# A change to a kernel

A Trainium2 kernel in raw Bass. Each change is traced through the code before it is run; then its result is given, and at the end why.

## The inputs

From the reference program:

~~~python
D_MODEL = 1024
BATCH = 1
SEQ = 256
DEPTH = 2
CTX_LEN = 256
GRID_W = 64
N_EVEN = (DEPTH + 1) // 2
N_ODD = DEPTH // 2
EPS = 1e-6
CONV_W = 3
SSD_HEADS = 8
SSD_HEAD_DIM = 64
SSD_INNER = SSD_HEADS * SSD_HEAD_DIM
SSD_GROUPS = 2
SSD_STATE = 64
SSD_CHUNK = 128
SSD_CONV_DIM = SSD_INNER + 2 * SSD_GROUPS * SSD_STATE
ATT_Q_HEADS = 8
ATT_KV_HEADS = 2
ATT_HEAD_DIM = 64
ATT_BLOCK = 128
WINDOW = 128
ROPE_THETA = 10000.0
ML_HEADS = 8
ML_QK_DIM = 64
ML_V_DIM = 128
ML_CHUNK = 128
ML_INNER = ML_HEADS * ML_V_DIM
ML_QKV = 2 * ML_HEADS * ML_QK_DIM + ML_INNER
N_EXPERTS = 16
N_GROUPS = 4
TOPK_GROUP = 1
TOP_K = 2
D_EXPERT = 512
EVEN_SIZES = (SSD_INNER, SSD_CONV_DIM, 2 * SSD_HEADS, ATT_Q_HEADS * ATT_HEAD_DIM, ATT_KV_HEADS * ATT_HEAD_DIM, ATT_KV_HEADS * ATT_HEAD_DIM)
EVEN_IN = sum(EVEN_SIZES)
EVEN_MIX = SSD_INNER + ATT_Q_HEADS * ATT_HEAD_DIM
ODD_SIZES = (ML_QKV, ML_INNER, 2 * ML_HEADS, 2 * ML_HEADS)
ODD_IN = sum(ODD_SIZES)
~~~

The reference program's inputs, by name, type and shape:

~~~text
x: float32 [1, 256, 1024]
c: float32 [1, 1024]
ctx: float32 [1, 256, 1024]
c_ctx: float32 [1024]
router_w: float32 [1024, 16]
router_b: float32 [16]
norm_mix: float32 [2, 1024]
norm_ffn: float32 [2, 1024]
w_mod: float32 [2, 1024, 6144]
b_mod: float32 [2, 6144]
ev_w_in: float32 [1, 1024, 2064]
ev_conv_w: float32 [1, 3, 768]
ev_conv_b: float32 [1, 768]
ev_dt_bias: float32 [1, 2, 8]
ev_a_log: float32 [1, 2, 8]
ev_d_skip: float32 [1, 8]
ev_ssd_norm: float32 [1, 512]
ev_q_norm: float32 [1, 64]
ev_k_norm: float32 [1, 64]
ev_sink: float32 [1, 8]
ev_w_out: float32 [1, 1024, 1024]
od_w_in: float32 [1, 1024, 3104]
od_conv_w: float32 [1, 3, 2048]
od_conv_b: float32 [1, 2048]
od_igate_b: float32 [1, 2, 8]
od_fgate_b: float32 [1, 2, 8]
od_head_norm: float32 [1, 1024]
od_w_out: float32 [1, 1024, 1024]
moe_w1: float32 [2, 16, 1024, 512]
moe_w3: float32 [2, 16, 1024, 512]
moe_w2: float32 [2, 16, 512, 1024]
~~~

## The kernel

This version passes the check below. Parts that the changes do not touch are left out, as marked.

~~~python
import concourse.bass as bass
from concourse import mybir
from concourse.alu_op_type import AluOpType as ALU
import numpy as np
F32 = mybir.dt.float32
BF16 = mybir.dt.bfloat16
U32 = mybir.dt.uint32
ACT = mybir.ActivationFunctionType
AX = mybir.AxisListType
P = 128
D = 1024
KD = D // P
NT = 4
TOK = NT * P
STREAM = 256
H = 8
DIR1 = 32
ROWS = DIR1 + H
PARTS = 2 * DIR1 + H
# ... lines 20 to 24 left out
QKV = 768
OD_CONV = 2048
OD_GATES = 3072
DV = 128
VA = DV + 1
# ... lines 30 to 34 left out
NSLOT = 4
# ... lines 36 to 40 left out
def tile_of(step, d):
    return step if d == 0 else (1, 0, 3, 2)[step]
def hybrid_program(nc, x, c, ctx, c_ctx, router_w, router_b, norm_mix, norm_ffn, w_mod, b_mod,
# ... lines 44 to 48 left out
    def S(name):
        if name not in sems:
            sems[name] = nc.alloc_semaphore(name)
        return sems[name]
    def counter():
        seen = {}
        def more(name, k=1):
# ... lines 56 to 62 left out
    cf = sb("cf", [P, const_f.shape[1]])
# ... lines 64 to 68 left out
    modrow = sb("modrow", [P, 512])
    mcol = sb("mcol", [P, 2, 48, 2])
# ... lines 71 to 76 left out
    hnorm = sb("hnorm", [P, D])
# ... lines 78 to 92 left out
    ident = cf[:, 0:P]
    eiota = cf[:, 128:144]
    edesc = cf[:, 144:160]
    tokid = cf[:, 160:164]
    ones = cf[:, 164:164 + P]
    cosb = cf[:, 292:292 + 128].rearrange("p (t n) -> p t n", t=2)
# ... lines 99 to 105 stand in the diff
    upper = cb[:, 2 * P:3 * P]
    decmask = [cb[:, 384 + 512 * d:384 + 512 * (d + 1)] for d in range(2)]
    iotab = cb[:, 2432:2432 + P]
    headsel = cb[0:PARTS, 2560 + 6 * NT:2560 + 6 * NT + H]
# ... lines 110 to 114 left out
    def view(at, shape, dt=F32):
        n = int(np.prod(shape))
        assert at + n <= AREA, (at + n, AREA)
        v = arena[:, at:at + n]
        names = "abcd"[:len(shape)]
        if len(shape) == 1:
            return v
        return v.rearrange(f"p ({' '.join(names)}) -> p {' '.join(names)}", **dict(zip(names, shape)))
# ... lines 123 to 125 left out
    xbcT = view(8192, [6, TOK])
# ... lines 127 to 129 left out
    btok = view(18432, [NT, P])
    cbT = view(18944, [2, NT, P])
    sq = view(19968, [4, TOK])
    tq = view(22016, [4, TOK])
    cq = view(24064, [NT, 4, ROWS])
    catT = hT
    grow_out = [view(7168, [D]), view(6144, [D])]
    grow_comb = [view(17408, [D]), view(18432, [D])]
# ... lines 138 to 146 stand in the diff
    eb = view(21504 + 160, [4, ROWS])
    qT = view(4096, [4, TOK])
    kT2 = view(6144, [2, TOK])
    kdup = view(7168, [NT, 4, 64])
# ... lines 151 to 158 left out
    psum = nc.alloc_psum_tensor("psum", [P, 8, 512], F32)
    def bank(b, n=512):
        return psum[:, b, 0:n]
# ... lines 162 to 168 left out
    FIRST = 4
# ... lines 170 to 202 left out
    pe_more, act_more, dve_more, pool_more, sp_more = (counter() for _ in range(5))
    pe, act, dve, pool, sp = nc.tensor, nc.scalar, nc.vector, nc.gpsimd, nc.sync
    def dve_step(ins):
        ins.then_inc(S("dve_step"), 1)
        dve.wait_ge(*dve_more("dve_step"))
    def act_step(ins):
        ins.then_inc(S("act_step"), 1)
        act.wait_ge(*act_more("act_step"))
    def pool_step(ins):
        ins.then_inc(S("pool_step"), 1)
# ... lines 213 to 249 left out
    def act_setup():
        act.wait_ge(*act_more("cols_ready"))
        act.activation(stat2[:, 0, 0:16], colsa[:, 32:48], ACT.Exp, scale=-1.0).then_inc(S("c_exp"), 1)
    def act_setup_rest():
        act.wait_ge(S("params"), PARAMS_IN)
        act.activation(rowpar[:, 4:5], rowpar[:, 1:2], ACT.Exp).then_inc(S("c_exp"), 1)
    def pe_setup():
        pe.wait_ge(S("first_params"), 16 * len(FIRST_PARAMS))
        pe.transpose(psum[:, 0, 0:16], rc[0:16, :], ident[0:16, 0:16]).then_inc(S("cols_full"), 1)
# ... lines 259 to 279 left out
    def dve_setup_rest():
# ... lines 281 to 287 left out
        dve_step(dve.tensor_scalar(rowpar[:, 4:5], rowpar[:, 4:5], -1.0, None, ALU.mult))
        dve_step(dve.tensor_scalar(qkw[:, 1:8, :], qkw[:, 0:1, :].broadcast_to([P, 7, 64]), 1.0, None, ALU.mult))
        dve_step(dve.tensor_scalar(qkw[:, 9, :], qkw[:, 8, :], 1.0, None, ALU.mult))
# ... lines 291 to 298 stand in the diff
            j = 32 * (k % 4)
            mm = pe.matmul(psum[j:j + 32, 7, :], spad[:, k, :], w[:, k, :], start=k < 4, stop=k >= 4)
# ... lines 301 to 308 stand in the diff
        pe_mod_cols(m)
    def act_mod(m):
        act.wait_ge(*act_more("mod_full"))
        if m > 0:
            act.wait_ge(*act_more("modcol_full"))
        act.activation(modrow[:], bank(7), ACT.Copy).then_inc(S("modrow_ready"), 1)
# ... lines 315 to 322 stand in the diff
        v2 = bcol[:, :, MODC * l + a:MODC * l + b]
        for s_ in range(2):
            dve.tensor_tensor(v[:, :, :, s_], v[:, :, :, s_], v2, ALU.add).then_inc(S("mod_done"), 1)
# ... lines 326 to 373 left out
    def act_evac_ht(l, which, tiles, k):
        act.wait_ge(*act_more("ht_full", 1 if k == 0 else 2))
        for dst, src, a, b in ht_halves(l, which, tiles, k):
            last = act.activation(dst, src, ACT.Identity, bias=b, scale=a)
        last.then_inc(S("ht_act"), 1)
# ... lines 379 to 387 left out
    def dve_norm_rows(l, which, tiles):
        dve.wait_ge(S("acol_ready"), ACOL_AFTER[l, which])
        for k in range(1, KD, 2):
            dve.wait_ge(*dve_more("ht_full", 2))
            for dst, src, a, b in ht_halves(l, which, tiles, k):
                last = dve.tensor_scalar(dst, src, a, b, ALU.mult, ALU.add)
            last.then_inc(S("ht_dve"), 1)
# ... lines 395 to 416 left out
    def pe_in_even():
        done, at = [], None
        for i, (kind, b, who) in enumerate(IN_EVEN):
# ... lines 420 to 422 left out
            bk = i % 6
            pos = EV0 + {"xbc": b // 4, "dt": 1, "kv": 2, "q": 3, "z": 4}[kind]
            if pos != at:
                weights_here(pos)
                at = pos
# ... lines 428 to 442 left out
    def act_in_even(*kinds):
        for i, (kind, b, who) in enumerate(IN_EVEN):
# ... lines 445 to 448 left out
            if kind == "xbc":
                ins = act.activation(raw[:, b, :, 1:STREAM + 1], src.rearrange("p (s n) -> p s n", s=2), ACT.Copy)
            elif kind == "kv":
                ins = act.activation(qkv[:, b, 512:QKV], src[:, 0:256], ACT.Copy)
            elif kind == "q":
                ins = act.activation(qkv[:, b, 0:512], src, ACT.Copy)
            else:
                ins = act.activation(zs[:, b, :], src, ACT.Silu)
            ins.then_inc(S("in_act"), 1)
    def act_conv():
        for b in range(6):
            act.wait_ge(*act_more("conv_ready"))
            act.activation(xbcT[:, b, :], xbcT[:, b, :], ACT.Silu).then_inc(S("conv_done"), 1)
    def dve_conv(dst, src, wcol, bcol):
        dst = dst.rearrange("p (s n) -> p s n", s=src.shape[1])
# ... lines 464 to 467 left out
    def dve_in_even():
# ... lines 469 to 481 left out
        for d in range(2):
            a = slice(DIR1 * d, DIR1 * d + H)
            last = dve.tensor_tensor(sq[a, 0, :], sq[a, 0, :], gtmp[a, :], ALU.add)
            dve_step(last) if d == 0 else last.then_inc(S("in_dve"), 1)
    qn = view(16384, [10, 64])
    def dve_qk_norm():
# ... lines 488 to 494 left out
        for t in range(NT):
            qk = qk_of(t)
# ... lines 497 to 522 left out
    def act_log1p_exp(e):
        act.wait_ge(*act_more("row_dve"))
        act.activation(e, e, ACT.Exp, scale=-1.0).then_inc(S("row_act"), 1)
# ... lines 526 to 530 left out
    def dve_true_order(dst, src, nq):
        dve_step(dve.tensor_copy(dst[0:DIR1, 0:nq, :], src[0:DIR1, 0:nq, :]))
        for q in range(nq):
            last = dve.tensor_copy(dst[DIR1:ROWS, q, :].rearrange("p (s n) -> p s n", s=2),
                                   src[DIR1:ROWS, q, :].rearrange("p (s n) -> p s n", s=2)[:, :, ::-1])
            dve_step(last) if q < nq - 1 else last.then_inc(S("tq_ready"), 1)
# ... lines 537 to 541 left out
    def pool_split(i, a, b, rest, parts):
        pool.wait_ge(S("dg_ready"), 2 * i + 1)
        for d in range(2):
            pool_step(pool.memset(parts[d][0:PARTS], 0.0))
        for d in range(2):
# ... lines 547 to 549 left out
            last = pool.tensor_tensor(parts[d][2 * DIR1:PARTS], rest[src], b[src], ALU.subtract)
            last.then_inc(S("pool_step" if d == 0 else "dg_ready"), 1)
            if d == 0:
                pool.wait_ge(*pool_more("pool_step"))
        pool.wait_ge(S("dg_ready"), 2 * i + 2)
# ... lines 555 to 560 left out
    def dve_ssd_rows():
# ... lines 562 to 568 left out
        for st in range(4):
# ... lines 570 to 576 left out
        dve.tensor_tensor(dg[0:ROWS, :, :], ETOT.unsqueeze(2).broadcast_to([ROWS, 4, ROWS]),
                          ident[0:ROWS, 0:ROWS].unsqueeze(1).broadcast_to([ROWS, 4, ROWS]), ALU.mult
                          ).then_inc(S("dg_ready"), 1)
    def act_ssd_rows():
# ... lines 581 to 585 left out
        for st in range(4):
            act.activation(d_[:, P * st:P * st + P], x0[:, P * st:P * st + P], ACT.Exp, scale=-1.0, bias=TOT[:, st:st + 1])
        act.activation(ETOT, TOT, ACT.Exp).then_inc(S("row_act"), 1)
    def pe_ssd_prepare():
# ... lines 590 to 597 left out
        for g in range(2):
            if g:
                pe.wait_ge(*pe_more("xs_ready", 1))
# ... lines 601 to 604 left out
        pe.wait_ge(*pe_more("xs_ready", 3))
# ... lines 606 to 612 left out
        pe.wait_ge(S("dg_ready"), 1)
        pe.matmul(bank(3, 4 * ROWS), ones[0:ROWS, :], dg[0:ROWS, :, :].rearrange("p s r -> p (s r)"), start=True, stop=True
                  ).then_inc(S("pre_full"), 1)
    def act_ssd_prepare():
        act.wait_ge(S("qk_normed"), 1)
        for t in range(NT):
            act.wait_ge(*act_more("pre_full"))
            act.activation(xs[:, t, :], bank(t), ACT.Copy).then_inc(S("xs_ready"), 1)
# ... lines 621 to 628 stand in the diff
        dve_step(dve.tensor_copy(cbT[:, 0].rearrange("p t n -> p (t n)"), bank(5)))
        dve.wait_ge(*dve_more("pre_full", 1))
# ... lines 631 to 646 stand in the diff
    def colq(t, q, d):
        return cq[:, t, q, DIR1 * d:DIR1 * d + H].unsqueeze(2).broadcast_to([P, H, 64])
    def heads(v):
        return v.rearrange("p (h n) -> p h n", h=H)
    SSD_MODS = [1] * 8
    SSD_MOD0 = [FIRST + sum(SSD_MODS[:i]) for i in range(8)]
    OUT_MOD = FIRST + sum(SSD_MODS)
# ... lines 654 to 666 stand in the diff
                pe.matmul(bank(g), identb, decmask[d], start=True, stop=False)
                for h in range(4):
                    r = 4 * g + h
# ... lines 670 to 712 stand in the diff
                pool.wait_ge(*pool_more("ydiag_full"))
# ... lines 714 to 771 stand in the diff
            dve.tensor_tensor(ysum[:, t, :], ysum[:, t, :], zs[:, t, :], ALU.mult).then_inc(S("yz_ready"), 1)
        dve_mod(OUT_MOD)
        dve.wait_ge(*dve_more("sum_ready", NT))
        dve_rstd(NT, SSD_IN)
        for t in range(NT):
            dve.scalar_tensor_tensor(ysum[:, t, :], ysum[:, t, :], stat2[:, 1, t:t + 1], ssdn[:], ALU.mult, ALU.mult
                                     ).then_inc(S("cat_ready"), 1)
    def act_ssd_out():
        for t in range(NT):
            act.wait_ge(*act_more("yz_ready"))
            act.activation(zs[:, t, :], ysum[:, t, :], ACT.Square, accum_out=stat[:, t:t + 1]).then_inc(S("sum_ready"), 1)
        act_mod(OUT_MOD)
        act_rstd(NT)
        for t in range(NT):
            act.wait_ge(*act_more("cat_full"))
            act.activation(catT[:, 0:4, P * t:P * t + P], bank(t).rearrange("p (b n) -> p b n", b=4), ACT.Copy
# ... lines 788 to 794 stand in the diff
            pe.wait_ge(*pe_more("cat_ready"))
            for b in range(4):
                mm = pe.transpose(psum[:, t, P * b:P * b + P], ysum[:, t, P * b:P * b + P], ident)
# ... lines 798 to 800 left out
    def dve_att_prepare():
        dve.wait_ge(S("cat_full"), NT)
        for g in range(2):
            last = dve.tensor_copy(kdup[:, :, 2 * g:2 * g + 2, :],
                                   qkv[:, :, 512 + 64 * g:576 + 64 * g].unsqueeze(2).broadcast_to([P, NT, 2, 64]))
            dve_step(last) if g == 0 else last.then_inc(S("qk_ready"), 1)
# ... lines 807 to 886 left out
    def act_att():
# ... lines 888 to 901 left out
        for i, (t, h) in enumerate(ATT):
# ... lines 903 to 907 left out
            act.activation(ESINK[:, i:i + 1], brd[:, 8 + h:9 + h], ACT.Exp, bias=NM[:, i:i + 1]).then_inc(S("sum_ready"), 1)
# ... lines 909 to 976 left out
    vaug = view(13328, [NT, H, VA])
    og = view(17456, [2, D])
# ... lines 979 to 981 left out
    hacc = view(4096, [2, D])
    qk = view(6144, [2, H, P])
    state = [view(19504 + 516 * d, [4, VA]) for d in range(2)]
    wto = [[view(20536 + 512 * g, [4, P]) for g in range(2)],
           [view(512 * g, [4, P]) for g in range(2)]]
    qe = [view(10768, [4, P]), view(1024, [4, P])]
    ktil = view(9232, [512])
    num = view(9744, [D])
    coq = rt[:, 0:NT * 3 * ROWS].rearrange("p (t q r) -> p t q r", t=NT, q=3)
    spb = rt[:, 480:600].rearrange("p (s r) -> p s r", s=3)
    dgo = rt[:, 600:720].rearrange("p (s r) -> p s r", s=3)
    den = rt[:, 720:744].rearrange("p (j h) -> p j h", j=3)
    chain = rt[:, 744:784].rearrange("p (j s) -> p j s", j=10)
    spb2 = rt[:, 784:808].rearrange("p (s r) -> p s r", s=3)
# ... lines 996 to 1001 left out
    def pe_in_odd():
        w = slot(OD0, 32)
        weights_here(OD0)
        pe_gates(0, [(w, H * q) for q in range(4)], (range(KD), range(KD))).then_inc(S("in_full"), 2)
# ... lines 1006 to 1015 left out
        at = None
        for j, (kind, b) in enumerate(IN_ODD):
# ... lines 1018 to 1025 left out
            if pos != at:
                weights_here(pos)
                at = pos
# ... lines 1029 to 1050 left out
    def act_in_odd():
# ... lines 1052 to 1059 left out
        for j, (kind, b) in enumerate(IN_ODD):
# ... lines 1061 to 1067 left out
            bk = (j + 2) % 4
            if kind == "q":
                act.activation(rawo[:, j % 4, 1, 1:STREAM + 1], bank(bk, STREAM), ACT.Copy).then_inc(S("raw_ready"), 1)
# ... lines 1071 to 1080 left out
    def dve_in_odd():
        dve_step(dve.memset(sqo[0:ROWS, :, :], 0.0))
        for side in (0, STREAM + 1):
            last = dve.memset(rawo[:, :, :, side:side + 1], 0.0)
            dve_step(last) if side == 0 else last.then_inc(S("raw_cleared"), 1)
        dve_step(dve.memset(vaug[:, :, :, DV:VA], 1.0))
        dve.wait_ge(S("in_full"), EVEN_FILLS + 2)
        for q, par in ((0, 2), (1, 3)):
            for d in range(2):
                a = slice(DIR1 * (2 * q + d), DIR1 * (2 * q + d) + H)
                ins = dve.tensor_scalar(sqo[DIR1 * d:DIR1 * d + H, q, :], psum[a, 0, :], rowpar[a, par:par + 1], None, ALU.add)
                dve_step(ins) if d == 0 else ins.then_inc(S("gates_read"), 1)
        dve.wait_ge(S("gates_read"), 2)
        dve_log1p_abs(rows(sqo, 1), rows(sqo, 2))
        def tok(j):
# ... lines 1096 to 1098 left out
            dst = ktok[:, :, P * b:P * b + P] if kind == "k" else vaug[:, :, b, 0:DV]
            dve.tensor_copy(dst, src).then_inc(S("tok_done"), 1)
# ... lines 1101 to 1123 left out
    def dve_od_rows():
# ... lines 1125 to 1128 left out
        for st in range(4):
# ... lines 1130 to 1132 left out
        for st in range(4):
# ... lines 1134 to 1138 left out
        for st in range(3):
# ... lines 1140 to 1146 left out
        for st in (2, 3):
# ... lines 1148 to 1152 left out
        for q in (b, w4, d5):
            last = dve.memset(q[:, 0:STREAM], 0.0)
            dve_step(last) if q is not d5 else last.then_inc(S("row_dve"), 1)
    def dve_od_rows_end():
# ... lines 1157 to 1160 left out
        dve.tensor_tensor(dgo[0:ROWS, :, :], SPA[:, 0:3].unsqueeze(2).broadcast_to([ROWS, 3, ROWS]),
                          ident[0:ROWS, 0:ROWS].unsqueeze(1).broadcast_to([ROWS, 3, ROWS]), ALU.mult
                          ).then_inc(S("dg_ready"), 1)
    def act_od_rows():
        v, f, b, w4, d5 = (rows(sqo, q) for q in range(5))
        act.wait_ge(*act_more("row_dve"))
        for st in range(3):
            a = slice(P * st, P * st + P)
            act.activation(f[:, a], v[:, a], ACT.Exp, bias=DEL[:, st:st + 1])
        act.activation(w4, w4, ACT.Exp, scale=-1.0)
        act.activation(d5, d5, ACT.Exp)
        act.activation(SPA[:, 0:3], SPA[:, 0:3], ACT.Exp).then_inc(S("row_act"), 1)
    def pe_ml_prepare():
# ... lines 1174 to 1180 left out
        pe.wait_ge(S("dg_ready"), 3)
# ... lines 1182 to 1184 left out
        for n in range(4):
            t, odd = n // 2, n % 2
            for h in range(4):
                hh = 2 * h + odd
# ... lines 1189 to 1192 left out
    def dve_ml_prepare():
# ... lines 1194 to 1200 left out
        for lo in range(2):
            a = slice(64 * lo, 64 * lo + 64)
            for d in range(2):
                dve_step(dve.tensor_copy(spb2[a, :, 4 * d:4 * d + 4], spb[a, :, DIR1 * d + lo:DIR1 * d + H:2]))
        for n in range(4):
            dve.wait_ge(*dve_more("pre_full"))
            last = dve.tensor_scalar(qk[:, n // 2].rearrange("p (h o) n -> p o h n", o=2)[:, n % 2],
# ... lines 1208 to 1215 stand in the diff
            t = tile_of(st, d)
            if n:
                pe.wait_ge(*pe_more("qe_ready"))
            for b in range(4):
                for lo in range(2):
                    r = 2 * b + lo
                    mm = pe.matmul(psum[64 * lo:64 * lo + 64, 6, P * b:P * b + P],
                                   headsel[:, r:r + 1].broadcast_to([PARTS, 64]),
                                   ml_parts[d][0:PARTS, 1, P * (t - 2):P * (t - 1)], start=True, stop=True)
            mm.then_inc(S("einter_full"), 1)
            for g in range(2):
                if n:
                    pe.wait_ge(*pe_more("arg_ready"))
                pe.matmul(bank(4 + g), identb, decmask[d], start=True, stop=False)
                for h in range(4):
                    r = 4 * g + h
# ... lines 1232 to 1281 stand in the diff
            dve.scalar_tensor_tensor(heads(ktil), heads(ktok[:, t, :]), 0.125,
                                     coq[:, t, 1, DIR1 * d:DIR1 * d + H].unsqueeze(2).broadcast_to([P, H, 64]),
                                     ALU.mult, ALU.mult).then_inc(S("ktil_ready"), 1)
        def weights(n):
            st, d = SSD_ITER[4 + n]
            t = tile_of(st, d)
            dve.wait_ge(*dve_more("einter_full"))
            dve.tensor_tensor(qe[n % 2], qTo[:, :, P * (t - 2):P * (t - 1)], bank(6).rearrange("p (b n) -> p b n", b=4), ALU.mult
                              ).then_inc(S("qe_ready"), 1)
            for g in range(2):
                dve.wait_ge(*dve_more("dec_full"))
# ... lines 1293 to 1341 stand in the diff
        for i in range(4):
            for g in range(2):
                act.wait_ge(*act_more("arg_ready"))
                act.activation(wto[i % 2][g], wto[i % 2][g], ACT.Exp).then_inc(S("exp_ready"), 1)
    OUT_ORDER = [1, 0]
    def dve_ml_out(t):
        dve_step(dve.tensor_tensor(num, hacc[:, t, :], hacc[:, t, :], ALU.mult))
        dve_step(dve.tensor_reduce(stat[:, 0:H], num.rearrange("p (h n) -> p h n", h=H), AX.X, ALU.add))
        dve_rstd(H, DV)
        rstd = stat2[:, 1, 0:H]
        dve_step(dve.tensor_scalar(rstd, rstd, 0.5, None, ALU.mult))
        v = hacc[:, t, :]
# ... lines 1354 to 1360 stand in the diff
                for b in range(4):
                    mm = pe.transpose(psum[:, 2 * t + half, P * b:P * b + P], hacc[:, t, 512 * half + P * b:512 * half + P * b + P], ident)
                mm.then_inc(S("cat_full"), 1)
        pe.wait_ge(*pe_more("cat_act", 4))
    def act_ml_out():
        for t in OUT_ORDER:
# ... lines 1367 to 1413 left out
        for bk, g0, g1 in ((3, 0, 4), (2, 4, 6)):
# ... lines 1415 to 1418 left out
    def act_router(l, tiles):
# ... lines 1420 to 1423 left out
        act.activation(modrow[:, 0:n], bank(4, n), ACT.Copy).then_inc(S("srow_ready"), 1)
        act.wait_ge(*act_more("neg_ready"))
        v = rtv(0, [NT, E])[:, 0:len(tiles), :]
        act.activation(v, v, ACT.Exp, scale=-1.0).then_inc(S("sig_exp"), 1)
# ... lines 1428 to 1435 left out
        act.activation(lrow[:, 5, :].rearrange("p (h n) -> p h n", h=2),
                       psum[0:3 * E, 7, 0:HALF].unsqueeze(1).broadcast_to([3 * E, 2, HALF]), ACT.Copy).then_inc(S("lrow_ready"), 1)
# ... lines 1438 to 1449 left out
        p1, e1, q1, r1_, one = (rtv(600 + 8 * j, [2, NT])[:, :, 0:n] for j in range(5))
# ... lines 1451 to 1497 left out
        for bk, g0, g1 in ((3, 0, 4), (2, 4, 6)):
# ... lines 1499 to 1706 left out
        dst = ring[:, pos % NSLOT, 0:src.shape[1] * src.shape[2]].rearrange("p (k n) -> p k n", k=src.shape[1])
# ... lines 1708 to 1716 left out
        at = {}
# ... lines 1718 to 1759 left out
    def extra_rounds(eng, l, tiles, body, ahead=None):
# ... lines 1761 to 1771 left out
    XPOS = [MOE_BASE[l] + IN_RING for l in range(2)]
# ... lines 1773 to 1786 left out
    def pool_extra(l, tiles):
# ... lines 1788 to 1791 left out
        def body(r, e, n):
            pool.tensor_copy(idxg[:, 0:1], idx[:, bass.ds(r * E + e, 1)])
            pool.tensor_copy(idxg[:, 1:2], idy[:, bass.ds(r * E + e, 1)]).then_inc(extra(l, "turn"), 1)
# ... lines 1795 to 1800 left out
            pool.wait_ge(extra(l, "yout"), last)
# ... lines 1802 to 1870 left out
    def dve_combine(l, tiles):
        dve.wait_ge(S("grow_done"), GROW_AFTER[l][1])
        for i, t in enumerate(tiles):
# ... lines 1874 to 1877 left out
            last = i == len(tiles) - 1
# ... lines 1879 to 1888 left out
    with nc.Block() as block:
# ... lines 1890 to 2009 left out
        def _(eng):
# ... lines 2011 to 2037 left out
            pe_router(1, LAT)
            pe_moe(1)
            pe_extra(1, LAT)
# ... lines 2041 to 2048 stand in the diff
    f[:, 144:160] = E - np.arange(E)
    f[:, 160:164] = np.arange(P)[:, None] + P * np.arange(NT)
    f[:, 164:292] = 1.0
    n = 16
    inv = 10000.0 ** (-np.arange(n, dtype=np.float32) / n)
# ... lines 2054 to 2062 left out
        for part, scale in enumerate((token, token, choice)):
# ... lines 2064 to 2070 left out
    for j in range(2):
        at = 2560 + 3 * NT * j
# ... lines 2073 to 2091 left out
def kernel(**inputs):
# ... lines 2093 to 2095 left out
    arrays, args = {}, []
    const_f, const_b = constants()
    for name, a in [(n, inputs[n]) for n in INPUTS] + [("const_f", const_f), ("const_b", const_b)]:
        a = np.ascontiguousarray(a)
        arrays[f"in_{name}"] = a
        args.append(nc.dram_tensor(f"in_{name}", a.shape, mybir.dt.from_np(a.dtype), kind="ExternalInput").ap())
    args.append(nc.dram_tensor("out_x", (1, STREAM, D), F32, kind="ExternalOutput").ap())
# ... lines 2103 to 2105 left out
~~~

## The check

Each version is built for the chip and then run in the instruction-level simulator with its race detector on. The run must end, and the outputs must be finite and agree with the reference within bounds. A version can fail by a data race, a semaphore race, a deadlock, NaN or inf, wrong values, a read of memory that it has not written, or a refusal by the build. The simulator fills memory that was never written with NaN and refuses most reads of bytes that still belong to an earlier tile.

## Change 1, to the kernel above

~~~diff
--- before.py
+++ after.py
@@ -99,7 +99,6 @@
     sinb = cf[:, 420:420 + 128].rearrange("p (t n) -> p t n", t=2)
     listsum = cf[0:3 * E, 548:596].rearrange("p (l e) -> p l e", l=3)
     listadd = cf[:, 596:602]
-    streamsel = cf[:, 618:620]
     earlier = cf[:, 602:618].rearrange("p (i j) -> p i j", i=4)
     identb = cb[:, 0:P]
     onesb = cb[:, P:2 * P]
@@ -138,9 +137,8 @@
     ysum = view(4096, [NT, SSD_IN])
     xdt = [view(6144, [512]), view(0, [512])]
     xdd = [view(6656, [512]), view(512, [512])]
-    wts = [[view(at + 512 * g, [4, P]) for g in range(2)] for at in (19968, 22016)]
-    sbd = [view(7168 + 256 * d, [256]) for d in range(2)]
-    eb2 = view(23040, [3, 2, 4])
+    wts = [view(19968 + 512 * i, [4, P]) for i in range(2)]
+    sbd = [view(7168 + 512 * d, [512]) for d in range(2)]
     gtmp = view(4096 + 3200, [TOK])
     yoff = view(20992, [512])
     dg = view(21504, [4, ROWS])
@@ -291,8 +289,6 @@
     def mod_pos(m):
         return m if m < FIRST else m + 5
     def pe_mod_rows(m):
-        if m > 0:
-            pe.wait_ge(S("mcol_done"), m)
         weights_here(mod_pos(m))
         w = slot(mod_pos(m), 512)
         for k in range(KD):
@@ -301,8 +297,10 @@
         mm.then_inc(S("mod_full"), 1)
     def pe_mod_cols(m):
         pe.wait_ge(*pe_more("modrow_ready"))
+        if m > 0:
+            pe.wait_ge(*pe_more("mcol_done"))
         for b in range(4):
-            mm = pe.matmul(psum[:, 7, 2 * b:2 * b + 2], modrow[:, P * b:P * b + P], streamsel, start=True, stop=True)
+            mm = pe.transpose(psum[:, 6, P * b:P * b + P], modrow[:, P * b:P * b + P], ident)
         mm.then_inc(S("modcol_full"), 1)
     def pe_mod(m):
         pe_mod_rows(m)
@@ -315,8 +313,9 @@
     def dve_mod(m):
         l, ch = MODS[m]
         dve.wait_ge(*dve_more("modcol_full"))
-        dve.tensor_copy(mcol[:, l, 4 * ch:4 * ch + 4, :], bank(7, 8).rearrange("p (b r) -> p b r", b=4)
-                        ).then_inc(S("mcol_done"), 1)
+        dve.tensor_reduce(mcol[:, l, 4 * ch:4 * ch + 4, :],
+                          bank(6).rearrange("p (b g r) -> p b r g", b=4, g=4)[:, :, 0:2, :], AX.X, ALU.add
+                          ).then_inc(S("mcol_done"), 1)
     def dve_mod_bias(l, a, b):
         dve.wait_ge(S("mcol_done"), MODC * l + b)
         v = mcol[:, l, 4 * a:4 * b, :].rearrange("p (n b) s -> p b n s", b=4)
@@ -621,8 +620,7 @@
         act.wait_ge(*act_more("pre_full", 6))
         act.activation(eb.rearrange("p s r -> p (s r)"), bank(3, 4 * ROWS), ACT.Copy).then_inc(S("xs_ready"), 1)
     def dve_ssd_prepare():
-        for d in range(2):
-            dve_step(dve.memset(sbd[d], 0.0))
+        dve_step(dve.memset(sbd[0], 0.0))
         dve.wait_ge(*dve_more("pre_full", 5))
         dve_step(dve.tensor_copy(btok.rearrange("p t n -> p (t n)"), bank(4)))
         dve.wait_ge(*dve_more("pre_full", 1))
@@ -631,16 +629,11 @@
         dve_step(dve.tensor_copy(cbT[:, 1].rearrange("p t n -> p (t n)"), bank(0)))
         for j in range(2):
             dve.wait_ge(*dve_more("pre_full"))
-            ins = dve.tensor_copy(cq[:, 2 * j:2 * j + 2].rearrange("p t q r -> p (t q r)"), bank(1 + j, 320))
-            dve_step(ins) if j == 0 else ins.then_inc(S("ssd_prepared"), 1)
-        dve.wait_ge(S("ssd_prepared"), 1)
+            dve_step(dve.tensor_copy(cq[:, 2 * j:2 * j + 2].rearrange("p t q r -> p (t q r)"), bank(1 + j, 320)))
         dve.wait_ge(*dve_more("pre_full", 1))
         dve.wait_ge(S("xs_ready"), 5)
-    def dve_ssd_rest():
-        for g in range(2):
-            a = slice(64 * g, 64 * g + 64)
-            for d in range(2):
-                dve_step(dve.tensor_copy(eb2[a, :, d, :], eb[a, 0:3, DIR1 * d + 4 * g:DIR1 * d + 4 * g + 4]))
+        dve.memset(sbd[1], 0.0).then_inc(S("ssd_prepared"), 1)
+        dve.wait_ge(S("ssd_prepared"), 1)
         dve_step(dve.tensor_tensor(ysum.rearrange("p t (h n) -> p t h n", h=H), xs.rearrange("p t (h n) -> p t h n", h=H),
                           brd[:, 0:8].unsqueeze(1).unsqueeze(3).broadcast_to([P, NT, H, 64]), ALU.mult))
     SSD_ITER = [(st, d) for st in range(4) for d in range(2)]
@@ -654,13 +647,21 @@
     ATT = [(t, h) for t in range(NT) for h in range(H)]
     ATT_LEFT = 2 * MODC - OUT_MOD - 1
     ATT_MOD = {(len(ATT) // ATT_LEFT) * (j + 1) - 1: OUT_MOD + 1 + j for j in range(ATT_LEFT)}
-    yoff_psum = psum.rearrange("p b n -> p (b n)")[:, 3 * 512 + 256:4 * 512 + 256]
-    def ydiag_bank(i):
-        return 2 if i % 2 == 0 else 6
     def pe_ssd():
-        def decays(i):
-            st, d = SSD_ITER[i]
+        pe.wait_ge(S("ssd_prepared"), 1)
+        pe.wait_ge(S("dg_ready"), 2)
+        for i, (st, d) in enumerate(SSD_ITER):
             t = tile_of(st, d)
+            if st > 0:
+                pe.wait_ge(S("state_done"), i - 1)
+                if st > 1 or d > 0:
+                    pe.wait_ge(S("yoff_done"), i - 2)
+                pe.matmul(bank(3), xbcT[:, 5, P * t:P * t + P], sbd[d], start=True, stop=True).then_inc(S("yoff_full"), 1)
+            pe.wait_ge(*pe_more("xdt_ready"))
+            if st < 3:
+                if i:
+                    pe.wait_ge(S("state_done"), i)
+                pe.matmul(bank(4), btok[:, t, :], xdd[i % 2], start=True, stop=True).then_inc(S("state_full"), 1)
             for g in range(2):
                 if i:
                     pe.wait_ge(*pe_more("arg_ready"))
@@ -670,43 +671,23 @@
                     mm = pe.matmul(psum[:, g, P * h:P * h + P], headsel[:, r:r + 1].broadcast_to([PARTS, P]),
                                    ssd_parts[d][0:PARTS, P * t:P * t + P], start=False, stop=h == 3)
                 mm.then_inc(S("dec_full"), 1)
-        pe.wait_ge(S("dg_ready"), 2)
-        pe.wait_ge(S("ssd_prepared"), 1)
-        decays(0)
-        for i, (st, d) in enumerate(SSD_ITER):
-            t = tile_of(st, d)
-            if st > 0:
-                pe.wait_ge(S("state_done"), i - 1)
-                if st > 1 or d > 0:
-                    pe.wait_ge(S("yoff_done"), i - 2)
-                for g in range(2):
-                    a = slice(64 * g, 64 * g + 64)
-                    mm = pe.matmul(yoff_psum[:, 256 * g:256 * g + 256], xbcT[a, 5, P * t:P * t + P], sbd[d][a, :], start=True, stop=True)
-                mm.then_inc(S("yoff_full"), 1)
-            pe.wait_ge(*pe_more("xdt_ready"))
-            if st < 3:
-                if i:
-                    pe.wait_ge(S("state_done"), i)
-                for g in range(2):
-                    mm = pe.matmul(psum[64 * g:64 * g + 64, 5, 0:256], btok[:, t, 64 * g:64 * g + 64],
-                                   xdd[i % 2][:, 256 * g:256 * g + 256], start=True, stop=True)
-                mm.then_inc(S("state_full"), 1)
-            if i < 7:
-                decays(i + 1)
             pe_mod_rows(SSD_MOD0[i])
-            if i > 1:
-                pe.wait_ge(S("ydiag_done"), i - 1)
+            pe_mod_cols(SSD_MOD0[i])
+            if SSD_MODS[i] > 1:
+                pe_mod_rows(SSD_MOD0[i] + 1)
+            if i:
+                pe.wait_ge(*pe_more("ydiag_done"))
             for g in range(2):
                 pe.wait_ge(*pe_more("wts_ready"))
                 for h in range(4):
                     hh = 4 * g + h
-                    mm = pe.matmul(psum[:, ydiag_bank(i), 64 * hh:64 * hh + 64], wts[i % 2][g][:, h, :],
-                                   xdt[i % 2][:, 64 * hh:64 * hh + 64], start=True, stop=True)
+                    mm = pe.matmul(psum[:, 2, 64 * hh:64 * hh + 64], wts[g][:, h, :], xdt[i % 2][:, 64 * hh:64 * hh + 64],
+                                   start=True, stop=True)
             mm.then_inc(S("ydiag_full"), 1)
-            pe_mod_cols(SSD_MOD0[i])
+            if SSD_MODS[i] > 1:
+                pe_mod_cols(SSD_MOD0[i] + 1)
     def pool_ssd():
         pool.wait_ge(S("ssd_prepared"), 1)
-        pool.wait_ge(S("xs_ready"), 4)
         for i, (st, d) in enumerate(SSD_ITER):
             t = tile_of(st, d)
             if i >= 2:
@@ -714,58 +695,47 @@
             pool_step(pool.tensor_tensor(heads(xdd[i % 2]), heads(xs[:, t, :]), colq(t, 3, d), ALU.mult))
             pool.tensor_tensor(heads(xdt[i % 2]), heads(xs[:, t, :]), colq(t, 2, d), ALU.mult).then_inc(S("xdt_ready"), 1)
     def act_ssd():
-        def exps(i):
+        for i in range(8):
             for g in range(2):
                 act.wait_ge(*act_more("arg_ready"))
-                act.activation(wts[i % 2][g], wts[i % 2][g], ACT.Exp).then_inc(S("exp_ready"), 1)
-        exps(0)
-        for i in range(8):
-            act_mod(SSD_MOD0[i])
-            if i < 7:
-                exps(i + 1)
+                act.activation(wts[g], wts[g], ACT.Exp).then_inc(S("exp_ready"), 1)
+            for j in range(SSD_MODS[i]):
+                act_mod(SSD_MOD0[i] + j)
     def dve_ssd():
-        def args(i):
-            st, d = SSD_ITER[i]
+        for i, (st, d) in enumerate(SSD_ITER):
             t = tile_of(st, d)
-            if i > 1:
-                dve.wait_ge(S("ydiag_full"), i - 1)
+            if st > 0:
+                dve.wait_ge(*dve_more("yoff_full"))
+                dve.tensor_tensor(heads(yoff), heads(bank(3)), colq(t, 1, d), ALU.mult).then_inc(S("yoff_done"), 1)
+                dve.wait_ge(*dve_more("yoff_done"))
+                dve_step(dve.tensor_tensor(ysum[:, t, :], ysum[:, t, :], yoff, ALU.add))
+            if st < 3:
+                dve.wait_ge(*dve_more("state_full"))
+                for g in range(2):
+                    a = slice(64 * g, 64 * g + 64)
+                    v = sbd[d][a, 256 * g:256 * g + 256]
+                    col = DIR1 * d + 4 * g
+                    dve_step(dve.tensor_tensor(v.rearrange("p (h n) -> p h n", h=4), v.rearrange("p (h n) -> p h n", h=4),
+                                               eb[a, st, col:col + 4].unsqueeze(2).broadcast_to([64, 4, 64]), ALU.mult))
+                    last = dve.tensor_tensor(v, v, psum[a, 4, 256 * g:256 * g + 256], ALU.add)
+                    dve_step(last) if g == 0 else last.then_inc(S("state_done"), 1)
             for g in range(2):
                 dve.wait_ge(*dve_more("dec_full"))
-                dve.tensor_tensor(wts[i % 2][g], bank(g).rearrange("p (h n) -> p h n", h=4),
+                if i and g == 0:
+                    dve.wait_ge(S("ydiag_full"), i)
+                dve.tensor_tensor(wts[g], bank(g).rearrange("p (h n) -> p h n", h=4),
                                   cq[:, t, 0, DIR1 * d + 4 * g:DIR1 * d + 4 * g + 4].unsqueeze(2).broadcast_to([P, 4, P]),
                                   ALU.subtract).then_inc(S("arg_ready"), 1)
-        def diagonal(i):
-            t = tile_of(*SSD_ITER[i])
-            dve.wait_ge(S("ydiag_full"), i + 1)
-            dve.tensor_tensor(ysum[:, t, :], ysum[:, t, :], bank(ydiag_bank(i)), ALU.add).then_inc(S("ydiag_done"), 1)
-            dve.wait_ge(S("ydiag_done"), i + 1)
-        args(0)
-        dve_ssd_rest()
-        for i, (st, d) in enumerate(SSD_ITER):
-            t = tile_of(st, d)
             for g in range(2):
                 dve.wait_ge(*dve_more("exp_ready"))
-                dve.tensor_tensor(wts[i % 2][g], wts[i % 2][g], cbT[:, g, t, :].unsqueeze(1).broadcast_to([P, 4, P]), ALU.mult
+                dve.tensor_tensor(wts[g], wts[g], cbT[:, g, t, :].unsqueeze(1).broadcast_to([P, 4, P]), ALU.mult
                                   ).then_inc(S("wts_ready"), 1)
-            if st > 0:
-                dve.wait_ge(*dve_more("yoff_full"))
-                dve.tensor_tensor(heads(yoff), heads(yoff_psum), colq(t, 1, d),
-                                  ALU.mult).then_inc(S("yoff_done"), 1)
-            if st < 3:
-                v = sbd[d].rearrange("p (h n) -> p h n", h=4)
-                dve_step(dve.tensor_tensor(v, v, eb2[:, st, d, :].unsqueeze(2).broadcast_to([P, 4, 64]), ALU.mult))
-                dve.wait_ge(*dve_more("state_full"))
-                dve.tensor_tensor(sbd[d], sbd[d], bank(5, 256), ALU.add).then_inc(S("state_done"), 1)
-                dve.wait_ge(*dve_more("state_done"))
-            if i < 7:
-                args(i + 1)
-            if st > 0:
-                dve.wait_ge(*dve_more("yoff_done"))
-                dve_step(dve.tensor_tensor(ysum[:, t, :], ysum[:, t, :], yoff, ALU.add))
-            if i:
-                diagonal(i - 1)
             dve_mod(SSD_MOD0[i])
-        diagonal(7)
+            dve.wait_ge(*dve_more("ydiag_full"))
+            dve.tensor_tensor(ysum[:, t, :], ysum[:, t, :], bank(2), ALU.add).then_inc(S("ydiag_done"), 1)
+            if SSD_MODS[i] > 1:
+                dve_mod(SSD_MOD0[i] + 1)
+            dve.wait_ge(*dve_more("ydiag_done"))
     def dve_ssd_out():
         dve.wait_ge(S("in_act"), 18)
         for t in range(NT):
@@ -788,7 +758,7 @@
                            ).then_inc(S("cat_act"), 1)
     def pe_ssd_out():
         pe.wait_ge(*pe_more("arg_ready", 2))
-        pe.wait_ge(S("ydiag_done"), 8)
+        pe.wait_ge(*pe_more("ydiag_done"))
         pe.wait_ge(S("yoff_done"), 6)
         pe_mod(OUT_MOD)
         for t in range(NT):
@@ -1208,8 +1178,13 @@
                                      bank(3 + n).rearrange("p (h n) -> p h n", h=4), 0.125, None, ALU.mult)
             dve_step(last) if n < 3 else last.then_inc(S("ml_prepared"), 1)
         dve.wait_ge(S("ml_prepared"), 1)
+    NUM_ORDER = (0, 2, 4, 1, 3, 5, 7, 6)
+    def num_place(h):
+        return 2 * (h % 2) + h // 6, h // 2 % 3
     def sprod(i, b):
-        return psum[:, 2 * (i % 2) + b // 2, VA * (b % 2):VA * (b % 2) + VA]
+        bk = (7, 1) if i % 2 == 0 or i == 5 else (0, 2)
+        at = VA * b if b < 3 else VA
+        return psum[:, bk[b // 3], at:at + VA]
     def pe_ml():
         def decays(n):
             st, d = SSD_ITER[4 + n]
@@ -1232,50 +1207,55 @@
                     mm = pe.matmul(psum[:, 4 + g, P * h:P * h + P], headsel[:, r:r + 1].broadcast_to([PARTS, P]),
                                    ml_parts[d][0:PARTS, 0, P * (t - 2):P * (t - 1)], start=False, stop=h == 3)
                 mm.then_inc(S("dec_full"), 1)
-        def keep_busy():
+        def keep_busy(bk):
             for _ in range(2):
-                pe.matmul(bank(7), identb, decmask[0], start=True, stop=True)
+                pe.matmul(bank(bk), identb, decmask[0], start=True, stop=True)
+        def state_products(i):
+            st, d = SSD_ITER[i]
+            t = tile_of(st, d)
+            pe.wait_ge(*pe_more("ktil_ready"))
+            if i >= 2:
+                pe.wait_ge(S("sstate_done"), i if i == 5 else i - 1)
+            for b in range(4):
+                for lo in range(2):
+                    mm = pe.matmul(sprod(i, b)[64 * lo:64 * lo + 64], ktil[:, P * b + 64 * lo:P * b + 64 * lo + 64],
+                                   vaug[:, t, 2 * b + lo, :], start=True, stop=True)
+            mm.then_inc(S("sprod_full"), 1)
         pe.wait_ge(S("ml_prepared"), 1)
         pe.wait_ge(S("dg_ready"), 4)
         decays(0)
-        n_state = 0
-        for i, (st, d) in enumerate(SSD_ITER):
+        for i in range(4):
+            keep_busy(3)
+            state_products(i)
+        decays(1)
+        for n in range(4):
+            i = 4 + n
+            st, d = SSD_ITER[i]
             t = tile_of(st, d)
-            if st >= 2:
-                n = i - 4
-                if n == 0:
-                    decays(1)
-                keep_busy()
-                pe.wait_ge(S("qe_ready"), n + 1)
-                pe.wait_ge(S("sstate_done"), n_state)
-                if n:
-                    pe.wait_ge(S("num_done"), n)
-                for h in (0, 2, 4, 6, 1, 3, 5, 7):
-                    if h in (0, 4):
-                        keep_busy()
-                        pe.wait_ge(*pe_more("wts_ready"))
-                    a = 64 * (h % 2)
-                    b, j = 2 * (h % 2) + h // 6, h // 2 % 3
-                    o = psum[:, b, VA * j:VA * j + VA]
-                    pe.matmul(o, wto[n % 2][h // 4][:, h % 4, :], vaug[:, t, h, :], start=True, stop=False)
-                    mm = pe.matmul(o, qe[n % 2][a:a + 64, h // 2, :], state[d][a:a + 64, h // 2, :], start=False, stop=True)
-                mm.then_inc(S("num_full"), 1)
-                if n < 2:
-                    decays(n + 2)
-            if st < 3:
-                keep_busy()
-                pe.wait_ge(*pe_more("ktil_ready"))
-                if st == 2:
-                    pe.wait_ge(S("num_done"), d + 1)
-                elif i >= 2:
-                    pe.wait_ge(S("sstate_done"), i - 1)
-                for b in range(4):
-                    for lo in range(2):
-                        mm = pe.matmul(sprod(i, b)[64 * lo:64 * lo + 64], ktil[:, P * b + 64 * lo:P * b + 64 * lo + 64],
-                                       vaug[:, t, 2 * b + lo, :], start=True, stop=True)
-                mm.then_inc(S("sprod_full"), 1)
-                n_state += 1
-    NUM_BANKS = [(0, slice(0, 5, 2)), (1, slice(6, 7, 2)), (2, slice(1, 6, 2)), (3, slice(7, 8, 2))]
+            if n >= 2:
+                pe.wait_ge(S("sstate_done"), 6)
+                keep_busy(7)
+            pe.wait_ge(S("qe_ready"), n + 1)
+            pe.wait_ge(S("sstate_done"), max(i - 1, 4))
+            for h in NUM_ORDER:
+                if h in (0, 4):
+                    pe.wait_ge(*pe_more("wts_ready"))
+                if n and h in (0, 1):
+                    pe.wait_ge(S("num_done"), 2 * n - 1 + h)
+                if h == 6:
+                    pe.wait_ge(S("sstate_done"), min(i, 6))
+                    if st < 3:
+                        state_products(i)
+                a = 64 * (h % 2)
+                b, j = num_place(h)
+                o = psum[:, b, VA * j:VA * j + VA]
+                pe.matmul(o, wto[n % 2][h // 4][:, h % 4, :], vaug[:, t, h, :], start=True, stop=False)
+                mm = pe.matmul(o, qe[n % 2][a:a + 64, h // 2, :], state[d][a:a + 64, h // 2, :], start=False, stop=True)
+                if h in (4, 6):
+                    mm.then_inc(S("num_full"), 1)
+            if n < 2:
+                decays(n + 2)
+    NUM_PARTS = [[(0, slice(0, 5, 2), 0)], [(2, slice(1, 6, 2), 3), (3, slice(7, 8), 6), (1, slice(6, 7), 7)]]
     def dve_ml():
         def keys(st, d):
             t = tile_of(st, d)
@@ -1293,49 +1273,69 @@
                 dve.tensor_tensor(wto[n % 2][g], bank(4 + g).rearrange("p (h n) -> p h n", h=4),
                                   coq[:, t, 0, DIR1 * d + 4 * g:DIR1 * d + 4 * g + 4].unsqueeze(2).broadcast_to([P, 4, P]),
                                   ALU.add).then_inc(S("arg_ready"), 1)
+        def decayed(n):
+            t = tile_of(*SSD_ITER[4 + n])
+            for g in range(2):
+                dve.wait_ge(*dve_more("exp_ready"))
+                dve.tensor_tensor(wto[n % 2][g], wto[n % 2][g], qk[:, t - 2, 4 * g:4 * g + 4, :], ALU.mult
+                                  ).then_inc(S("wts_ready"), 1)
+        def results(n, part):
+            st, d = SSD_ITER[4 + n]
+            t = tile_of(st, d)
+            parts = NUM_PARTS[part]
+            ds = slice(0, 3) if part == 0 else slice(3, 8)
+            dve.wait_ge(S("num_full"), 2 * n + part + 1)
+            def nheads(h):
+                return len(range(*h.indices(H)))
+            def of_bank(bk, h):
+                return bank(bk, nheads(h) * VA).rearrange("p (h n) -> p h n", h=nheads(h))
+            for bk, h, at in parts:
+                dve_step(dve.tensor_copy(den[:, 0, at:at + nheads(h)], of_bank(bk, h)[:, :, DV]))
+            dve_step(dve.tensor_scalar(den[:, 1, ds], den[:, 0, ds], -1.0, None, ALU.mult))
+            dve_step(dve.tensor_tensor(den[:, 0, ds], den[:, 0, ds], den[:, 1, ds], ALU.max))
+            lows = coq[:, t, 2, DIR1 * d:DIR1 * d + H]
+            for h, at in ([(slice(0, 5, 2), 0)] if part == 0 else [(slice(1, 8, 2), 3), (slice(6, 7), 7)]):
+                dve_step(dve.tensor_tensor(den[:, 0, at:at + nheads(h)], den[:, 0, at:at + nheads(h)], lows[:, h], ALU.max))
+            dve_step(dve.reciprocal(den[:, 0, ds], den[:, 0, ds]))
+            dst = hacc[:, t - 2, :] if d == first_dir(t) else num
+            for bk, h, at in parts:
+                last = dve.tensor_tensor(dst.rearrange("p (h n) -> p h n", h=H)[:, h], of_bank(bk, h)[:, :, 0:DV],
+                                         den[:, 0, at:at + nheads(h)].unsqueeze(2).broadcast_to([P, nheads(h), DV]), ALU.mult)
+                dve_step(last) if (bk, h, at) != parts[-1] else last.then_inc(S("num_done"), 1)
+        def new_state(i):
+            st, d = SSD_ITER[i]
+            dve.wait_ge(S("sprod_full"), i + 1)
+            if i < 5:
+                keys(*SSD_ITER[i + 1])
+            for b in range(4):
+                v = state[d][:, b, :]
+                last = dve.scalar_tensor_tensor(v, v, spb2[:, st, 4 * d + b:4 * d + b + 1], sprod(i, b), ALU.mult, ALU.add)
+                dve_step(last) if b != 3 else last.then_inc(S("sstate_done"), 1)
+            dve.wait_ge(*dve_more("sstate_done"))
         keys(0, 0)
         weights(0)
-        for i, (st, d) in enumerate(SSD_ITER):
+        for i in range(4):
+            new_state(i)
+        for n in range(4):
+            st, d = SSD_ITER[4 + n]
             t = tile_of(st, d)
-            if st >= 2:
-                n = i - 4
-                for g in range(2):
-                    dve.wait_ge(*dve_more("exp_ready"))
-                    dve.tensor_tensor(wto[n % 2][g], wto[n % 2][g], qk[:, t - 2, 4 * g:4 * g + 4, :], ALU.mult
-                                      ).then_inc(S("wts_ready"), 1)
-                if n < 3:
-                    weights(n + 1)
-                if n < 2:
-                    dve_step(dve.scalar_tensor_tensor(og[:, n, :], og[:, n, :], 1.0, hnorm[:], ALU.add, ALU.mult))
-                if n == 3:
-                    dve_ml_out(OUT_ORDER[0])
-                dve.wait_ge(S("num_full"), n + 1)
-                for b, hs in NUM_BANKS:
-                    nh = len(range(*hs.indices(H)))
-                    dve_step(dve.tensor_copy(den[:, 0, hs], bank(b, nh * VA).rearrange("p (h n) -> p h n", h=nh)[:, :, DV]))
-                dve_step(dve.tensor_scalar(den[:, 1, :], den[:, 0, :], -1.0, None, ALU.mult))
-                dve_step(dve.tensor_tensor(den[:, 0, :], den[:, 0, :], den[:, 1, :], ALU.max))
-                dve_step(dve.tensor_tensor(den[:, 0, :], den[:, 0, :], coq[:, t, 2, DIR1 * d:DIR1 * d + H], ALU.max))
-                dve_step(dve.reciprocal(den[:, 0, :], den[:, 0, :]))
-                dst = hacc[:, t - 2, :] if d == first_dir(t) else num
-                for b, hs in NUM_BANKS:
-                    nh = len(range(*hs.indices(H)))
-                    last = dve.tensor_tensor(dst.rearrange("p (h n) -> p h n", h=H)[:, hs],
-                                             bank(b, nh * VA).rearrange("p (h n) -> p h n", h=nh)[:, :, 0:DV],
-                                             den[:, 0, hs].unsqueeze(2).broadcast_to([P, nh, DV]), ALU.mult)
-                    dve_step(last) if b < 3 else last.then_inc(S("num_done"), 1)
-                dve.wait_ge(*dve_more("num_done"))
-                if d != first_dir(t):
-                    dve_step(dve.tensor_tensor(hacc[:, t - 2, :], hacc[:, t - 2, :], num, ALU.add))
+            if n == 0:
+                decayed(0)
+            if n < 3:
+                weights(n + 1)
+            if n < 2:
+                dve_step(dve.scalar_tensor_tensor(og[:, n, :], og[:, n, :], 1.0, hnorm[:], ALU.add, ALU.mult))
+            if n == 3:
+                dve_ml_out(OUT_ORDER[0])
+            results(n, 0)
+            if n < 3:
+                decayed(n + 1)
+            results(n, 1)
+            dve.wait_ge(S("num_done"), 2 * n + 2)
+            if d != first_dir(t):
+                dve_step(dve.tensor_tensor(hacc[:, t - 2, :], hacc[:, t - 2, :], num, ALU.add))
             if st < 3:
-                dve.wait_ge(S("sprod_full"), i + 1)
-                if i < 5:
-                    keys(*SSD_ITER[i + 1])
-                for b in range(4):
-                    v = state[d][:, b, :]
-                    last = dve.scalar_tensor_tensor(v, v, spb2[:, st, 4 * d + b:4 * d + b + 1], sprod(i, b), ALU.mult, ALU.add)
-                    dve_step(last) if b != 3 else last.then_inc(S("sstate_done"), 1)
-                dve.wait_ge(*dve_more("sstate_done"))
+                new_state(4 + n)
     def first_dir(t):
         return 0 if t == 2 else 1
     def act_ml():
@@ -1354,7 +1354,7 @@
         dve_step(dve.tensor_tensor(heads(v), heads(v), rstd.unsqueeze(2).broadcast_to([P, H, DV]), ALU.mult))
         dve.tensor_tensor(v, v, og[:, t, :], ALU.mult).then_inc(S("cat_ready"), 1)
     def pe_ml_out():
-        pe.wait_ge(S("num_done"), 4)
+        pe.wait_ge(S("num_done"), 8)
         for t in OUT_ORDER:
             pe.wait_ge(*pe_more("cat_ready"))
             for half in range(2):
@@ -2041,8 +2041,7 @@
             pe_grow(1, 1, (0,))
     return len(sems)
 def constants():
-    f = np.zeros((P, 620), np.float32)
-    f[:, 618:620] = np.arange(P)[:, None] % DIR1 == np.arange(2)
+    f = np.zeros((P, 618), np.float32)
     f[:, 602:618] = np.where(np.tri(4, k=-1), -2e-38, np.where(np.eye(4), 1e30, 0.0)).reshape(1, 16)
     f[:, 0:P] = np.eye(P)
     f[:, 128:144] = np.arange(E)
~~~

### Trace

1. Hunks in order.
 - `streamsel` view and the two columns of `const_f` go (620 to 618).
 - `wts` becomes one pair at 19968 and 20480. `sbd` becomes two 512-word views at 7168 and 7680. `eb2` goes.
 - `pe_mod_rows` loses its `mcol_done` wait. `pe_mod_cols` gains one and transposes `modrow` into bank 6. `dve_mod` reduces bank 6.
 - `dve_ssd_prepare`: the second memset moves last and carries `ssd_prepared`; the initial `ysum` write follows it.
 - `pe_ssd`, `pool_ssd`, `act_ssd`, `dve_ssd`: unpipelined order, yoff in bank 3, state in bank 4, ydiag in bank 2.
 - `pe_ssd_out`: counted `ydiag_done` wait.
 - ML: new `sprod` banks, `NUM_ORDER`, `num_full` and `num_done` twice per n; `pe_ml_out` waits 8.

2. Modulation values. Rows 32g+r of bank 7 hold four partial sums. After the transpose, column 128b+32g+r holds them. The view `p (b g r) -> p b r g`, cut to r 0:2, is [P,4,2,4]; reducing X gives [P,4,2], the shape of the `mcol` slice. The old selector summed p%32==r, the same sum. VectorE reads PSUM and writes SBUF, and the fp32 transpose writes fp32 PSUM. Both are legal.

3. Does `pe_mod_rows(m)` overwrite bank 7 too early without its wait? The only printed modulation reader of bank 7 is now `act_mod`, and `pe_mod_cols(m-1)` waits `modrow_ready` first. Bank 6 is guarded by `pe_more("mcol_done")`: call m waits for value m, meaning `dve_mod(m-1)` completed. `modrow` is guarded by ACT's `modcol_full` wait. These close. Bank 6 beside other users: `pe_in_even` uses `i % 6`, SSD now uses 0 to 4 in its loop, and ML uses bank 6 after the modulations. The attention's banks are left out.

4. Space. `wts` ends at 20992 where `yoff` starts; `yoff` ends at 21504, `dg` at 21664, `eb` at 21824. `sbd` ends at 8192 where `xbcT` starts. `xdd[0]` ends at 7168. `gtmp` (7296 to 7808) overlaps `sbd`, and its printed user is VectorE. `const_f` ends at 602:618, so no printed view exceeds 618.

5. Block form of the state. `bank(3)` contracts all 128 state rows with 512 columns of `sbd`. Only blocks [64g.., 256g..] are ever updated; both memsets leave the rest zero, so the product equals the per-group one. Bank 4 holds all cross blocks, but only `psum[a, 4, 256 * g:...]` is read. `eb[a, ...]` and `v` both start at partition 0 or 64, the same quadrant.

6. Prepare. `ssd_prepared` rises on the `sbd[1]` memset, after VectorE waited `xs_ready` 5, so Pool's dropped `xs_ready` 4 wait is implied. The cq copies have `dve_step`. The moved `ysum` write (4096 to 6144) no longer follows `dec_full`, hence no longer follows `dg_ready` 2. Is anything there still read by Pool's split? Its argument views are left out; no printed view that Pool reads lies there. VectorE's own earlier uses are covered by its wait on `ssd_prepared` just before that write.

7. SSD, i=0. PE waits `ssd_prepared` and `dg_ready` 2, then `xdt_ready` 1, state into bank 4, decays into banks 0 and 1, modulation rows. DVE takes `state_full`, adds, writes `wts`; ACT exps, then `act_mod` sees `mod_full`; PE transposes; DVE multiplies, `wts_ready` 2, `dve_mod`, `ydiag_full` 1. No cycle.

8. SSD, i=2 and i=3. yoff waits `state_done` 1 and 2, exactly the update at i-2. At i=3 `yoff_done` 1 frees bank 3. Bank 4 waits `state_done` i. DVE does not wait on its own `state_done` before rescaling `sbd[d]` at i=2; is that read stale? It first waits `yoff_full` 1, whose matmul waited `state_done` 1, so the add has landed. `wts` is rewritten after `ydiag_full` i. Pool's reuse of `xdd[i % 2]` follows `ydiag_full` i-1, and matmuls finish in program order.

9. SSD, i=7. `arg_ready` on PE: 14 waits in the loop plus 2 in `pe_ssd_out` makes 16. `ydiag_done`: 7 plus 1 makes 8. `yoff_done`: 6. `state_full`: 6. All match. Bank 2 is read after `ydiag_full` and rewritten after `ydiag_done`.

10. ML placements. Heads 0, 2, 4 go to bank 0; 6 to bank 1 at 0; 1, 3, 5 to bank 2; 7 to bank 3. `sprod` puts b=0..2 at 0, 129, 258 (387 columns) and b=3 at 129 to 258. Does head 6 in bank 1 destroy sprod b=3? Columns differ, `start=True` clears bits and not data, and the product is already complete. Each head's two matmuls are adjacent, so no clear falls between them.

11. ML, i=0..3. Banks (7,1), (0,2), (7,1), (0,2). i=2 waits `sstate_done` 1, i=3 waits 2. `ktil` is rewritten after `sprod_full` i+1. `keep_busy(3)` has no reader before head 7, and bank 3's earlier read is closed by `ml_prepared`.

12. ML, n=0. PE waits `sstate_done` 4, writes heads 0, 2, 4 (`num_full` 1), 1, 3, 5, 7, then `state_products(4)`, then head 6 (`num_full` 2). Could DVE read bank 1 for state 4 while head 6 is written? `new_state(4)` comes after `results(0, 1)`, which waited `num_full` 2. The same wait protects `state[0]`.

13. ML, n=1. Head 0 waits `num_done` 1, head 1 waits 2, head 6 waits `sstate_done` 5, and only then does `state_products(5)` rewrite banks 7 and 1. `decays(2)` needs `weights(1)`, which DVE issues before `results(0, ...)`. DVE reaches `new_state(4)` without anything of n=1, so no cycle. `weights(2)` rewrites `wto[0]` after `num_full` 2.

14. ML, n=2 and 3. `keep_busy(7)` waits `sstate_done` 6, after the last bank 7 read. At n=3 the head waits are `num_done` 5 and 6; the final count is 8, as `pe_ml_out` asks. A left-out waiter on `num_done` would not be visible.

15. Denominators. Slots 3 to 5 are heads 1, 3, 5, slot 6 head 7, slot 7 head 6; `lows` uses `slice(1, 8, 2)` at 3 and `slice(6, 7)` at 7, the same order. `num` is added only after `num_done` 2n+2. `dve_ml_out` at n=3 reads tile 3, finished at n=2, and its use of `num` is stepped before `results(3, 0)` writes it.

16. Weighing. No printed line gives a fault. The riskiest new access is head 6 and `sprod` sharing bank 1, closed by `dve.wait_ge(S("num_full"), 2 * n + part + 1)` ahead of `new_state`. What remains uncertain is bank 6 in the left-out attention and the earlier `ysum` write. The forecast is a pass.

Verdict before the run: it passes the check (chance of passing: 83 in 100).

### Result

The version passed the check.

## Why change 1 passed

A near version failed with a data race:

~~~text
PsumBankConflict: PSUM bank conflict (core 0): PE WRITE(psum) and the earlier PE WRITE(psum) both use PSUM bank 0, partitions 0-31, and nothing orders them: the earlier instruction is PE instruction #2076 and engine PE is only synchronized with PE instructions through #2054. PSUM collision: two Tensor Engine matmuls from different row tiles (stationary operands at SBUF partitions 0 and 64, tiling mode 64x128) write the same PSUM bank quadrant (partitions 0-127 and 0-127) without ordering. The PE array runs different row tiles of one tiling mode concurrently; on trn2 this is NRT error 1004 (PSUM_COLLISION) at 4 or more fp32 columns per matmul and silently wrong sums at 1-2 columns.
[cut]
~~~

From that version to this one (the hunks that bear on the fault; 2 others are left out):

~~~diff
--- before.py
+++ after.py
@@ -1179,7 +1179,11 @@
             dve_step(last) if n < 3 else last.then_inc(S("ml_prepared"), 1)
         dve.wait_ge(S("ml_prepared"), 1)
+    NUM_ORDER = (0, 2, 4, 1, 3, 5, 7, 6)
+    def num_place(h):
+        return 2 * (h % 2) + h // 6, h // 2 % 3
     def sprod(i, b):
-        bk = (3, 7) if i % 2 == 0 or i == 5 else (0, 1)
-        return psum[:, bk[b // 2], VA * (b % 2):VA * (b % 2) + VA]
+        bk = (7, 1) if i % 2 == 0 or i == 5 else (0, 2)
+        at = VA * b if b < 3 else VA
+        return psum[:, bk[b // 3], at:at + VA]
     def pe_ml():
         def decays(n):
@@ -1229,27 +1233,28 @@
             st, d = SSD_ITER[i]
             t = tile_of(st, d)
-            if n < 2:
-                keep_busy(2) if n == 0 else None
-            else:
+            if n >= 2:
                 pe.wait_ge(S("sstate_done"), 6)
-                keep_busy(3)
+                keep_busy(7)
             pe.wait_ge(S("qe_ready"), n + 1)
             pe.wait_ge(S("sstate_done"), max(i - 1, 4))
-            for h in range(H):
+            for h in NUM_ORDER:
                 if h in (0, 4):
                     pe.wait_ge(*pe_more("wts_ready"))
-                if n and h in (0, 3):
-                    pe.wait_ge(S("num_done"), 2 * n - 1 + (h > 0))
+                if n and h in (0, 1):
+                    pe.wait_ge(S("num_done"), 2 * n - 1 + h)
+                if h == 6:
+                    pe.wait_ge(S("sstate_done"), min(i, 6))
+                    if st < 3:
+                        state_products(i)
                 a = 64 * (h % 2)
-                o = psum[:, h // 3, VA * (h % 3):VA * (h % 3) + VA]
+                b, j = num_place(h)
+                o = psum[:, b, VA * j:VA * j + VA]
                 pe.matmul(o, wto[n % 2][h // 4][:, h % 4, :], vaug[:, t, h, :], start=True, stop=False)
                 mm = pe.matmul(o, qe[n % 2][a:a + 64, h // 2, :], state[d][a:a + 64, h // 2, :], start=False, stop=True)
-                if h in (2, 7):
+                if h in (4, 6):
                     mm.then_inc(S("num_full"), 1)
-            if st < 3:
-                state_products(i)
             if n < 2:
                 decays(n + 2)
-    NUM_PARTS = [[(0, slice(0, 3))], [(1, slice(3, 6)), (2, slice(6, 8))]]
+    NUM_PARTS = [[(0, slice(0, 5, 2), 0)], [(2, slice(1, 6, 2), 3), (3, slice(7, 8), 6), (1, slice(6, 7), 7)]]
     def dve_ml():
         def keys(st, d):
~~~

The easiest place to break is the numerator in `pe_ml`. Its second product takes `qe[n % 2][a:a + 64, h // 2, :]` with `a = 64 * (h % 2)`, so even heads contract at partitions 0 to 63 and odd heads at 64 to 127: two row tiles. The rule, in the message and in the Trainium skill's PSUM page, is that different row tiles of one tiling mode must not write one bank quadrant unordered. Program order on the PE queue does not count.

`return 2 * (h % 2) + h // 6, h // 2 % 3` keeps them apart: heads 0, 2, 4 in bank 0, head 6 in bank 1, heads 1, 3, 5 in bank 2, head 7 in bank 3. No bank gets both row tiles from the numerator. The kernel before the change split banks by parity too.

The near version wrote `psum[:, h // 3, ...]`, which put heads 0, 1 and 2 in bank 0. Its message names bank 0, operands at partitions 0 and 64, and mode 64x128. The pair is likely the `qe` products of heads 0 and 1; the message gives only instruction numbers.

`sprod` shares banks 0, 1 and 2, but contracts all 128 partitions of `ktil`. In SSD, `bank(3)` is now written by one full-height matmul.

The trace in hindsight. The forecast was right, but its reasons miss the main risk: no step asks about row tiles. Step 10 lists the banks correctly, then tests only columns and start flags, and step 16 calls head 6 beside `sprod` in bank 1 the riskiest access.

Step 13 is false in "without anything of n=1": before `new_state(4)`, VectorE runs `weights(1)`, which waits `einter_full` and `dec_full` from `decays(1)`, and `decayed(1)`, which waits `exp_ready`. There is still no cycle, since PE issues `decays(1)` before the loop over n.

Steps 3, 6 and 14 left doubts on unprinted lines: bank 6 in the attention, what Pool's split reads near `ysum`, other waiters on `num_done`. The pass settles these for the simulator run only; the chip was not run.

To carry over. When matmul outputs are repacked into PSUM banks, list for each bank the start partitions of the stationary operands that write it, and check that no two different row tiles of one tiling mode share a bank quadrant without a semaphore order or an explicit drain between them.
